# A change to a kernel

A Trainium2 kernel in Tile. Each change is traced through the code before it is run; then its result is given, and at the end why.

## The inputs

From the reference program:

~~~python
D_MODEL = 1024
BATCH = 1
SEQ = 512
DEPTH = 2
CHUNK = 64
N_META = 16
ROPE_THETA = 10000.0
EPS = 1e-6
A_HEADS = 4
A_DK = 128
A_DV = 128
A_CONV = 4
B_HEADS = 4
B_DH = 128
IDX_HEADS = 8
IDX_DIM = 64
TOPK_MAX = 256
TOPK_DIV = 4
Q_BLOCK = 64
D_FF = 2816
FFN_CONV = 3
A_WIDTH = A_HEADS * A_DV
B_WIDTH = B_HEADS * B_DH
IN_SPLITS = (A_HEADS * A_DK, A_HEADS * A_DK, A_WIDTH, A_WIDTH, A_HEADS, A_HEADS,
             B_WIDTH, B_DH, B_DH, IDX_HEADS * IDX_DIM, IDX_DIM, IDX_HEADS)
IN_COLS = sum(IN_SPLITS)
SPLIT_POINTS = tuple(int(c) for c in np.cumsum(IN_SPLITS)[:-1])
kernel_name = "hybrid_gdn_dsa_convffn_meta"
_drawn_inputs = setup_inputs
def setup_inputs(seed: int = 0) -> dict:
    key = jax.random.key(seed)
    ks = jax.random.split(key, 24)
    L, D = DEPTH, D_MODEL
    f32 = jnp.float32
    def nrm(k, shape, scale):
        return jax.random.normal(k, shape, f32) * scale
    def gain(k, shape):
        return 1.0 + nrm(k, shape, 0.02)
    a_init = jax.random.uniform(ks[5], (L, A_HEADS), f32, 1.0, 16.0)
    dt = jnp.exp(jax.random.uniform(ks[6], (L, A_HEADS), f32, math.log(1e-3), math.log(1e-1)))
    return {
        "x": nrm(ks[0], (BATCH, SEQ, D), 1.0),
        "meta_tokens": nrm(ks[1], (N_META, D), 0.5),
        "norm_mix": gain(ks[2], (L, D)),
        "w_in": nrm(ks[3], (L, D, IN_COLS), D ** -0.5),
        "conv_a": nrm(ks[4], (L, A_CONV, 2 * A_HEADS * A_DK + A_WIDTH), 0.5),
        "a_log": jnp.log(a_init),
        "dt_bias": dt + jnp.log(-jnp.expm1(-dt)),
        "a_out_norm": gain(ks[7], (L, A_DV)),
        "q_norm": gain(ks[8], (L, B_DH)),
        "k_norm": gain(ks[9], (L, B_DH)),
        "kidx_norm": gain(ks[10], (L, IDX_DIM)),
        "w_branch_a": nrm(ks[11], (L, A_WIDTH, D), A_WIDTH ** -0.5),
        "w_branch_b": nrm(ks[12], (L, B_WIDTH, D), B_WIDTH ** -0.5),
        "w_gate": nrm(ks[13], (L, D, 2 * D), D ** -0.5),
        "b_gate": nrm(ks[14], (L, 2 * D), 0.1),
        "w_out": nrm(ks[15], (L, D, D), D ** -0.5),
        "norm_ffn": gain(ks[16], (L, D)),
        "w_up": nrm(ks[17], (L, D, 2 * D_FF), D ** -0.5),
        "conv_ffn": nrm(ks[18], (L, FFN_CONV, D_FF), 0.5),
        "w_down": nrm(ks[19], (L, D_FF, D), D_FF ** -0.5),
    }
def setup_inputs(seed=0):
    import zlib
    import numpy as np
    out = dict(_drawn_inputs(seed))
    spreads = {}
    factors = {'a_out_norm': 5.133,
     'q_norm': 8.0,
     'k_norm': 8.0,
     'kidx_norm': 4.836,
     'b_gate': 2.824,
     'norm_ffn': 2.952}
    for name, (base, spread) in spreads.items():
        noise = np.random.default_rng([zlib.crc32(name.encode()), seed]).standard_normal(out[name].shape)
        drawn = base * np.exp(spread * noise) if base else spread * noise
        out[name] = __import__('jax').numpy.asarray(drawn.astype(out[name].dtype))
    for name, factor in factors.items():
        out[name] = (out[name] * factor).astype(out[name].dtype)
    return out
~~~

## The kernel

This version passes the check below. Parts that the changes do not touch are left out, as marked.

~~~python
import math
from contextlib import ExitStack
import numpy as np
import concourse.bacc as bacc
import concourse.bass as bass
import concourse.tile as tile
from concourse import mybir
from concourse.bass_utils import run_bass_kernel_spmd
F32 = mybir.dt.float32
F32R = mybir.dt.float32r
AF = mybir.ActivationFunctionType
ALU = mybir.AluOpType
PSUM = bass.MemoryType.PSUM
DRAM = bass.MemoryType.DRAM
L, D, T, NM, SEQ = 2, 1024, 528, 16, 512
KT = D // 128
FF = 2816
FT = FF // 128
EPS = 1e-6
BIG = 1e30
# ... lines 21 to 28 stand in the diff
C_MK = C_TRI + 192
C_LM = C_MK + 128
C_I64 = C_LM + 384
# ... lines 32 to 86 left out
        _trunk(es, tc, nc, a, dbg or (lambda *x: None))
def _trunk(es, tc, nc, a, dump):
    pool = lambda n, b, **k: es.enter_context(tc.tile_pool(name=n, bufs=b, **k))
# ... lines 90 to 102 stand in the diff
            return v
        names = "abcd"[:len(shape) - 1]
# ... lines 105 to 112 stand in the diff
    mneg = cst[:, C_PW:C_PW + 16]
    def cc(o, n):
# ... lines 115 to 130 stand in the diff
            self.x.append(x)
            if k == 0:
                S.activation(self.sq[:, t0:], hk[:, t0:], AF.Square)
            else:
# ... lines 135 to 142 stand in the diff
            for i in range(5):
                o = 0 if i == 0 else NM + 128 * (i - 1)
                PE.matmul(ps[:, i:i + 1], self.sq[:, o:o + 128], ones[:, :1], start=True, stop=True)
            ms = p1.tile([128, 5], F32, tag="ms", name="ms", bufs=2)
# ... lines 147 to 153 stand in the diff
                PE.matmul(o, st[:, i:i + 1].to_broadcast([128, 128]), ident[:, :n], start=True, stop=True)
            S.activation(rb[:, :400], b0, AF.Copy)
            S.activation(rb[:, 400:], b1, AF.Copy)
            self.st, self.rb = st, rb
    def weights(src, n):
        w = pw.tile([128, WC * 128], F32, tag="wst", name="wst", bufs=3)
        nc.sync.dma_start(w[:, :n], src)
        h = pw.tile([128, WC * 128], F32R, tag="wh", name="wh")
        lo = pw.tile([128, WC * 128], F32R, tag="wl", name="wl")
        S.activation(h[:, :n], w[:, :n], AF.Copy)
        V.tensor_tensor(lo[:, :n], w[:, :n], h[:, :n].bitcast(F32), op=sub)
        return h, lo
    def dense(src, kts, rhs, t0, n):
        ps = acc()
# ... lines 168 to 185 stand in the diff
        nonlocal hsrc
        vec = vecs[l]
        last = l == L - 1
        t0, hn = (12, 258) if last else (0, 264)
        X = nm.x
        def vc(o, n=1):
            return vec[:, o:o + n]
        Q = lambda i, shape, dt=F32, name=None: p1.tile(shape, dt, tag=f"Q{i}", name=name or f"Q{i}")
        def tokproj(src, cols, tts, banks):
            for kk in range(KT):
                h, lo = weights(src[:, kk * cols:(kk + 1) * cols], cols)
                for k in range(1):
                    for w, part in ((h, 0), (h, 1), (lo, 0)):
                        for tt, b in zip(tts, banks):
# ... lines 200 to 211 stand in the diff
        ca, sa, ci, si = rt(E_CA, 64), rt(E_SA, 64), rt(E_CI, 32), rt(E_SI, 32)
        et = Q(10, [128, 2112], name="etmp")
        tcq = et[:, 0:640].rearrange("p (t d) -> p t d", t=5)
        tsq = et[:, 640:1280].rearrange("p (t d) -> p t d", t=5)
        gq = lambda h: bc(vc(V_QN + 64 * h, 64)[:, None, :], [128, 5, 64])
        G.tensor_tensor(tcq[:, :, :64], ca, gq(0), op=mul)
        G.tensor_tensor(tcq[:, :, 64:], ca, gq(1), op=mul)
# ... lines 219 to 228 left out
        for tt in range(5):
# ... lines 230 to 236 left out
            jk = p2.tile([128, 128], F32, tag="junk", name="junk", bufs=2)
# ... lines 238 to 243 left out
        for tt in range(5):
# ... lines 245 to 247 left out
            V.scalar_tensor_tensor(kx, m[:, 80:208], kr[:, tt, 1:2], vc(V_KN, 128), op0=mul, op1=mul)
            h2 = lambda o, n: et[:, o:o + n].rearrange("p (a b) -> p a b", a=2)
            r1, r2 = h2(e0 + 128, 128), h2(e0 + 256, 128)
            kx2 = kx.rearrange("p (a b) -> p a b", a=2)
            V.tensor_tensor(r1, kx2, bc(ca[:, tt][:, None, :], [128, 2, 64]), op=mul)
            V.tensor_tensor(r2, kx2, bc(sa[:, tt][:, None, :], [128, 2, 64]), op=mul)
            ko = h2(e0 + 384, 128)
            V.tensor_tensor(ko[:, 0], r1[:, 0], r2[:, 1], op=sub)
            V.tensor_tensor(ko[:, 1], r1[:, 1], r2[:, 0], op=add)
            pt = sm([128, 128], "kTp")
            PE.transpose(pt, et[:, e0 + 384:e0 + 512], ident)
            if tt == 0:
                S.activation(kT[:, :NM], pt[:, :NM], AF.Copy)
            else:
                S.activation(kT[:, NM + 128 * (tt - 1):NM + 128 * tt], pt, AF.Copy)
# ... lines 263 to 265 left out
            V.scalar_tensor_tensor(ix, m[:, :64], kr[:, tt, 0:1], vc(V_KI, 64), op0=mul, op1=mul)
            ix2 = ix.rearrange("p (a b) -> p a b", a=2)
            q1, q2 = h2(e0 + 576, 64), h2(e0 + 640, 64)
            V.tensor_tensor(q1, ix2, bc(ci[:, tt][:, None, :], [128, 2, 32]), op=mul)
            V.tensor_tensor(q2, ix2, bc(si[:, tt][:, None, :], [128, 2, 32]), op=mul)
            io = et[:, e0 + 704:e0 + 832].rearrange("p (a b c) -> p a b c", a=2, b=2)
            V.tensor_tensor(io[:, :, 0], bc(q1[:, 0][:, None, :], [128, 2, 32]), bc(q2[:, 1][:, None, :], [128, 2, 32]), op=sub)
            V.tensor_tensor(io[:, :, 1], bc(q1[:, 1][:, None, :], [128, 2, 32]), bc(q2[:, 0][:, None, :], [128, 2, 32]), op=add)
            pt = sm([128, 128], "ikTp")
            PE.transpose(pt, et[:, e0 + 704:e0 + 832], ident)
            S.activation(ikT[:, 128 * (tt - 1):128 * tt], pt, AF.Copy)
# ... lines 277 to 283 stand in the diff
        def rope_heads(ps, nh, hd, tcs, tss, name):
            r1, r2 = rq[:, rq_n[0] % 2, 0], rq[:, rq_n[0] % 2, 1]
            rq_n[0] += 1
            f = lambda t: t.rearrange("p (h a d) -> p h a d", h=nh, a=2)
            x, y1, y2 = f(ps), f(r1), f(r2)
            for u in range(2):
                V.tensor_tensor(y1[:, :, u], x[:, :, u], bc(tcs[u][:, None, :], [128, nh, hd]), op=mul)
                V.tensor_tensor(y2[:, :, u], x[:, :, 1 - u], bc(tss[u][:, None, :], [128, nh, hd]), op=mul)
            V.tensor_tensor(y1[:, :, 0], y1[:, :, 0], y2[:, :, 0], op=sub)
            V.tensor_tensor(y1[:, :, 1], y1[:, :, 1], y2[:, :, 1], op=add)
            return r1
        iqTt = Q(5, [128, 3, 4, 128], name="iqT")
        iqT = [iqTt[:, i] for i in range(3)]
        for i in range(1, 4):
            tt = i + 1
            r = rope_heads(ib[i - 1], 8, 32, (ci[:, tt], ci[:, tt]), (si[:, tt], si[:, tt]), "iq")
            pt = sm([128, 4, 128], "iqTp")
            for j in range(4):
# ... lines 302 to 311 stand in the diff
        qss = p1.tile([128, 5, 4], F32, tag="qss", name="qss")
        mq = None
        for tt in tts:
            s = st[:, tt:tt + 1]
            jk = p2.tile([128, 128], F32, tag="junk", name="junk", bufs=2)
            for h in range(4):
                S.activation(jk[:, :128], qb[tt][:, 128 * h:128 * h + 128], AF.Square, scale=s,
                             accum_out=qss[:, tt, h:h + 1])
            V.tensor_scalar(qss[:, tt], qss[:, tt], 1.0 / 128, EPS, op0=mul, op1=add)
            G.tensor_tensor(qs[:, tt], qss[:, tt], mneg[:, :4], op=ALU.pow)
            V.tensor_scalar(qs[:, tt], qs[:, tt], s, 128 ** -0.5, op0=mul, op1=mul)
            r = rope_heads(qb[tt], 4, 64, (tcq[:, tt, :64], tcq[:, tt, 64:]), (tsq[:, tt, :64], tsq[:, tt, 64:]), "bq")
            if tt == 0:
                V.tensor_tensor(r.rearrange("p (h d) -> p h d", h=4), r.rearrange("p (h d) -> p h d", h=4),
                                bc(qs[:, 0, :, None], [128, 4, 128]), op=mul)
            pt = sm([128, 4, 128], "bqTp")
            for j in range(4):
                PE.transpose(pt[:, j], r[:, 128 * j:128 * j + 128], ident)
            if tt == 0:
                mq = p1.tile([128, 4, NM], F32, tag="mq", name="mq")
                S.activation(mq, pt[:, :, :NM], AF.Copy)
            else:
# ... lines 334 to 339 stand in the diff
        w = p1.tile([128, 5, 4], F32, tag="sw", name="sw")
        lw = p1.tile([128, 5, 4], F32, tag="slw", name="slw")
        gt = p1.tile([128, 5, 4], F32, tag="sg", name="sg")
        be = p1.tile([128, 5, 4], F32, tag="sbe", name="sbe")
        V.tensor_tensor(x, ab[:, :, 0:4], bc(vc(V_DT, 4)[:, None, :], [128, 5, 4]), op=add)
        V.scalar_tensor_tensor(ax, x, -1.0, x, op0=mul, op1=mx)
        S.activation(u, ax, AF.Exp, scale=-1.0)
        V.tensor_scalar(w, u, 1.0, None, op0=add)
        S.activation(lw, w, AF.Ln)
        V.tensor_scalar(ax, w, -1.0, None, op0=add)
        V.tensor_tensor(u, u, ax, op=sub)
        V.reciprocal(w, w)
        V.tensor_tensor(u, u, w, op=mul)
        V.tensor_tensor(lw, lw, u, op=add)
        V.scalar_tensor_tensor(lw, x, 0.0, lw, op0=mx, op1=add)
# ... lines 355 to 358 left out
        V.tensor_scalar(be, be, 0.5, 0.5, op0=mul, op1=add)
# ... lines 360 to 362 left out
        for kind, (off, rhs) in enumerate(((E_TRI, gt), (E_TOT, gt), (E_SEL, be))):
# ... lines 364 to 368 left out
        for kind in range(3):
            for hh in range(2):
                r = slice(64 * hh, 64 * hh + 64)
                V.tensor_copy(dk[r, kind, 0], dps[r, kind, 0, 2 * hh:2 * hh + 2])
                V.tensor_copy(dk[r, kind, 1:].rearrange("p (a c) h -> p c a h", c=2),
                              dps[r, kind, 1:3].rearrange("p c (a h) -> p c a h", h=4)[:, :, :, 2 * hh:2 * hh + 2])
        gc, bet = dk[:, 0], dk[:, 2]
        egl = p1.tile([128, 9, 4], F32, tag="egl", name="egl")
        S.activation(egl[:, 0], dps[:, 1, 0, :4], AF.Exp)
        S.activation(egl[:, 1:].rearrange("p (a c) h -> p c a h", c=2),
                     dps[:, 1, 1:3].rearrange("p c (a h) -> p c a h", h=4), AF.Exp)
        ekt = p1.tile([128, 9, 2], F32, tag="ekt", name="ekt")
# ... lines 381 to 424 stand in the diff
        aon = p1.tile([128, 1], F32, tag="aon", name="aon")
        V.tensor_scalar(aon, vc(V_AON), 0.5, None, op0=mul)
        state = [None]
        def gdn(tok, tt, chunks, levels):
            g = len(chunks)
            c0 = chunks[0]
            n = NM if tt == 0 else 64 * g
            gi = grp[0]
            grp[0] += 1
            def part(t, o, names, **k):
                m = int(np.prod(list(k.values())))
                return t[:, o:o + m].rearrange("p (%s) -> p %s" % (names, names), **k)
# ... lines 437 to 450 stand in the diff
                    PE.transpose(tk[:, c, hp], flat(kqc(c, hp)[:, 0:2]), ident)
                    PE.transpose(tv[:, c, hp], flat(vac(c, hp)), ident)
                    PE.transpose(tq[:, c, hp], flat(kqc(c, hp)[:, 2:4]), ident)
                    jk = p2.tile([128, 128], F32, tag="junk", name="junk", bufs=2)
                    S.activation(jk[:, :128], tk[:, c, hp], AF.Square, accum_out=ssq[:, 0, c, hp:hp + 1])
                    S.activation(jk[:, :128], tq[:, c, hp], AF.Square, accum_out=ssq[:, 1, c, hp:hp + 1])
            V.tensor_scalar(ssq, ssq, 0.25, EPS, op0=mul, op1=add)
            rr = p2.tile([128, 2, g, 2], F32, tag="rr", name="rr")
            G.tensor_tensor(rr, ssq, mneg[:, :4 * g].rearrange("p (a b c) -> p a b c", a=2, b=g), op=ALU.pow)
            rk, rq = rr[:, 0], rr[:, 1]
            sk = p2.tile([128, g, 2], F32, tag="sk", name="sk")
            V.tensor_tensor(sk, ssq[:, 0], rk, op=mul)
# ... lines 463 to 482 stand in the diff
                V.tensor_tensor(ks[:, :, hp, 1], x[:, :, 3], eg[:, :, hp, 0], op=mul)
                V.tensor_tensor(ks[:, :, hp, 2], x[:, :, 2], eg[:, :, hp, 1], op=mul)
            E = part(gt10, 512 * (gi % 2), "a b c d", a=2, b=g, c=2, d=64)
            d = E[:, 1]
            for hh in range(2):
                r = slice(64 * hh, 64 * hh + 64)
                V.tensor_tensor(d[r], gb[r, :, :, hh], bc(gc[r, c0:c0 + g, :, None], [64, g, 2, 64]), op=sub)
            V.tensor_scalar(E[:, 0], d, -1.0, 0.0, op0=mul, op1=mn)
            V.tensor_scalar(d, d, 0.0, None, op0=mn)
            S.activation(E, E, AF.Exp)
# ... lines 493 to 518 stand in the diff
                        r = slice(64 * hh, 64 * hh + 64)
                        if fin:
                            PE.matmul(p[r, ch], Tm[r, ch], W[r, ch], start=True, stop=True)
                        else:
                            PE.matmul(p[r, ch], W[r, ch], Tm[r, ch], start=True, stop=True)
                if fin:
                    V.tensor_tensor(U, U, p, op=sub)
                else:
                    V.tensor_tensor(Tm, Tm, p, op=sub)
                    V.transpose(U, Tm)
            ub = p2.tile([128, g, 2, 64], F32, tag="ub", name="ub", bufs=2)
            V.tensor_tensor(ub.rearrange("p c h s -> p (c h) s"), U, bc(bpf[:, :, None], [128, 2 * g, 64]), op=mul)
# ... lines 531 to 537 stand in the diff
                        PE.matmul(pa[:, h], flat(ks[:, c, hp, 2 * hh:2 * hh + 2]), s0[:, h], start=(h == 0), stop=False, skip_group_check=True)
                    r_ = p2.tile([128, 2, 128], F32, tag="r", name="r", bufs=1)
                    for hh in range(2):
                        r = slice(64 * hh, 64 * hh + 64)
# ... lines 542 to 548 stand in the diff
                        PE.matmul(py[r, hp], ub[r, c, hp], r_[r, hp], start=True, stop=True)
                y = p2.tile([128, 2, 128], F32, tag="y", name="y", bufs=1)
                S.activation(y, py, AF.Copy)
                for hp in range(2):
                    for hh in range(2):
                        r = slice(64 * hh, 64 * hh + 64)
                        o = slice(64 - 64 * hh, 128 - 64 * hh)
                        PE.matmul(pa[o, 2 * hh + hp], E[r, 1, c, hp], y[r, hp],
                                  start=(s0 is None and hp == 0), stop=True, skip_group_check=True)
                if c0 + c < 8:
# ... lines 559 to 565 stand in the diff
                            h = 2 * hh + hp
                            if s0 is None:
                                V.tensor_copy(s1[:, h], pd[:, hp])
                            else:
                                V.scalar_tensor_tensor(s1[:, h], s0[:, h], egl[:, c0 + c, h:h + 1], pd[:, hp], op0=mul, op1=add)
# ... lines 571 to 575 left out
            for c in range(g):
                for hp in range(2):
                    jk = p2.tile([128, 128], F32, tag="junk", name="junk", bufs=2)
# ... lines 579 to 583 left out
            V.tensor_scalar(oss, oss, 1.0 / 128, EPS, op0=mul, op1=add)
            fo = p2.tile([128, g, 2], F32, tag="fo", name="fo")
# ... lines 586 to 592 stand in the diff
            for hh in range(2):
# ... lines 594 to 600 stand in the diff
            gdn(NM + 128 * p, p + 1, [1 + 2 * p, 2 + 2 * p], 5)
        dump(f"oA{l}", oA)
        masks = [cc(C_M0, 144)]
        for i in range(1, 4):
            n = 128 * (i + 1)
            mk = p1.tile([128, NM + n], F32, tag=f"mk{i}", name=f"mk{i}")
            sc = mk[:, NM:]
            for h in range(8):
                r = slice(64 * (h % 2), 64 * (h % 2) + 64)
                ps = sm([128, n], "isc")
# ... lines 611 to 628 left out
        ps = sm([64, NM], "mlog")
# ... lines 630 to 633 left out
        S.activation(pm, ps, AF.Exp, bias=nb[:, 0:1], accum_out=nb[:, 1:2])
        V.reciprocal(nb[:, 2:3], nb[:, 1:2])
        V.tensor_scalar(pm, pm, nb[:, 2:3], None, op0=mul)
        pt = sm([NM, 64], "mpT")
# ... lines 638 to 640 left out
        po = sm([128, 4, NM], "mo")
        PE.matmul(po, vt[:NM, 0], pts.rearrange("p (h t) -> p h t", h=4), start=True, stop=True)
        S.activation(oB[:, :, :NM], po, AF.Copy)
        for i in range(4):
# ... lines 645 to 650 left out
            for h in range(4):
                for j, (x0, x1) in enumerate(parts):
                    ps = sm([128, x1 - x0], "logit")
                    PE.matmul(ps, bqT[:, i, 128 * h:128 * h + 128], kT[:, x0:x1], start=True, stop=True)
                    V.tensor_tensor_reduce(Pt[:, h, x0:x1], ps, masks[i][:, x0:x1], 1.0, -3e38, op0=add, op1=mx,
                                           accum_out=mxs[:, j, h:h + 1])
# ... lines 657 to 659 left out
            for h in range(4):
                S.activation(Pt[:, h, :n], Pt[:, h, :n], AF.Exp, scale=qs[:, i + 1, h:h + 1], bias=nb[:, h:h + 1],
                             accum_out=sums[:, h:h + 1])
# ... lines 663 to 665 left out
            po = sm([128, 4, 128], "oBT")
            for j in range(i + 2):
                x0, m = (0, NM) if j == 0 else (NM + 128 * (j - 1), 128)
                pt = sm([m, 4, 128], "PTp")
# ... lines 670 to 676 left out
                PE.matmul(po, vt[:m, j], pts[:m], start=(j == 0), stop=(j == i + 1))
            S.activation(oB[:, :, NM + 128 * i:NM + 128 * i + 128], po, AF.Copy)
        dump(f"oB{l}", oB)
        hb = p1.tile([128, 16], F32, tag="hb", name="hb")
        V.tensor_scalar(hb, vc(V_BG, 16), 0.5, None, op0=mul)
        tg = []
# ... lines 683 to 689 stand in the diff
            nc.gpsimd.dma_start(t[:, t0:], gg[:, t0:])
            tg.append(t)
        def split(o, q0, name):
            hl = [Q(q0 + i, [128, 4, T], F32R, name=name + "hl"[i]) for i in range(2)]
            for h in range(4):
                S.activation(hl[0][:, h, t0:], o[:, h, t0:], AF.Copy)
                V.tensor_tensor(hl[1][:, h, t0:], o[:, h, t0:], hl[0][:, h, t0:].bitcast(F32), op=sub)
            return hl
        def reload(t, tag):
            s = p2.tile([128, T], F32, tag=tag, name=tag, bufs=2 if tag == "gl" else 1)
# ... lines 700 to 702 left out
        oBs = split(oB, 6, "oB")
        for m in range(8):
# ... lines 705 to 711 stand in the diff
        Y = []
        oAs = split(oA, 0, "oA")
        for m in range(8):
            g = reload(tg[m], "gl")
# ... lines 716 to 722 stand in the diff
            x = yt[:, m % 2]
# ... lines 724 to 736 stand in the diff
            nf.feed(m, hk, t0)
            dump(f"h1_{l}_{m}", hk)
        return nf, h1, t0, hn
    def ffn(l, nf, h1, t0, hn):
        vec = vecs[l]
        last = l == L - 1
        X = nf.x
        Yf = []
        for j in range(FT):
            if j % 2 == 0:
                yt = p1.tile([128, 2, 2, T], F32R, tag=f"Q{j // 2}", name=f"F{j // 2}")
            y = yt[:, j % 2]
            ps = dense(a["w_up"][l, 2 * j], KT, lambda k, part: X[k][:, part], t0, hn)
            if j == 0:
                nf.stats(t0)
# ... lines 752 to 758 stand in the diff
            for i in range(1, 3):
                V.scalar_tensor_tensor(cv[:, t0:], cs[:, t0 + i:i + T], vec[:, cw + i:cw + i + 1], cv[:, t0:], op0=mul, op1=add)
            th = p2.tile([128, T], F32, tag="th", name="th", bufs=2)
            S.activation(th[:, t0:], cv[:, t0:], AF.Tanh, scale=0.5)
# ... lines 763 to 780 stand in the diff
                t = dr.tile([128, T], F32, name=f"g{l}_{m}")
                nc.gpsimd.dma_start(t, hk)
                h2.append(t)
# ... lines 784 to 799 stand in the diff
    f = lambda n: np.ascontiguousarray(np.asarray(inputs[n]))
    h0 = np.concatenate([f("meta_tokens"), f("x")[0]], 0).T
    out = {"h0": h0.reshape(KT, 128, T).transpose(1, 0, 2)}
    out["cst"], out["early"] = _consts()
    def ptok(w):
        return w.reshape(L, KT, 128, -1).transpose(0, 2, 1, 3).reshape(L, 128, -1)
# ... lines 806 to 818 left out
    u = pfeat(f("w_up"))
    out["w_up"] = np.stack([u[:, :FT], u[:, FT:]], 2).reshape(L, 2 * FT, 128, D)
# ... lines 821 to 828 stand in the diff
    vec[:, :, V_AON] = f("a_out_norm")
    for o, n in ((V_QN, "q_norm"), (V_KN, "k_norm"), (V_KI, "kidx_norm"), (V_ALOG, "a_log"), (V_DT, "dt_bias")):
        t = f(n)
        vec[:, :, o:o + t.shape[1]] = t[:, None, :]
    out["vec"] = vec
    return {k: np.ascontiguousarray(v, dtype=np.float32) for k, v in out.items()}
# ... lines 835 to 844 left out
~~~

## The check

Each version is built for the chip and then run in the instruction-level simulator with its race detector on. The run must end, and the outputs must be finite and agree with the reference within bounds. A version can fail by a data race, a semaphore race, a deadlock, NaN or inf, wrong values, a read of memory that it has not written, or a refusal by the build. The simulator fills memory that was never written with NaN and refuses most reads of bytes that still belong to an earlier tile. Tile gives a tile its slot at its first write; tiles of one tag take their slots in the order in which the code first writes them, while other ready work may be reordered; a deadlock over slots is found when the kernel is built. The race detector takes semaphore waits and drains, with what follows from them, as order. Queue order serves between TensorE's matmuls and transposes, except in the row-tile case below; on another engine it does not order a compute instruction's write after an earlier compute instruction's read, whatever the distance. It also counts as data races, when nothing orders them, two engines on one PSUM bank and 32-partition quadrant, reads included; two matmuls from different row tiles of one tiling mode into one bank and quadrant; and two Pool instructions in which different Q7 cores both read or both write the same 16 partitions, the cores being counted from each operand's start partition. A wait on an engine's compute instruction covers its earlier compute instructions. Most reads of SBUF or PSUM bytes last written under another tensor's name are refused, padding included.

## Change 1, to the kernel above

~~~diff
--- before.py
+++ after.py
@@ -21,8 +21,8 @@
 WC = 4
 SEL = -3e38
 INV = -2e38
-V_NMIX, V_NFFN, V_CONVA, V_CONVF, V_BG, V_AON = 0, 8, 16, 64, 130, 146
-V_QN, V_KN, V_KI, V_ALOG, V_DT, V_END = 147, 275, 403, 467, 471, 475
+V_CONVA, V_CONVF, V_BG, V_AON = 0, 48, 114, 130
+V_QN, V_KN, V_KI, V_ALOG, V_DT, V_END = 131, 259, 387, 451, 455, 459
 C_ID = 0
 C_ONE = 128
 C_TRI = 256
@@ -90,13 +90,14 @@
     p1 = pool("p1", 1)
     pw = pool("pw", 2)
     p2 = pool("p2", 2)
-    acc_p = pool("acc", 2, space=PSUM)
-    sm_p = pool("sm", 4, space=PSUM)
+    acc_p = pool("acc", 3, space=PSUM)
+    g_p = pool("gp", 3, space=PSUM)
+    x_p = pool("xp", 2, space=PSUM)
     dr = pool("dr", 1, space=DRAM)
     V, S, G, PE = nc.vector, nc.scalar, nc.gpsimd, nc.tensor
     mul, add, sub, mx, mn = ALU.mult, ALU.add, ALU.subtract, ALU.max, ALU.min
-    def sm(shape, name="sm"):
-        t = sm_p.tile([128, 512], F32, tag="sm", name=name)
+    def sm(shape, name="sm", tag="x"):
+        t = {"x": x_p, "g": g_p, "acc": acc_p}[tag].tile([128, 512], F32, tag=tag, name=name)
         n = int(np.prod(shape[1:]))
         v = t[:shape[0], :n]
         if len(shape) == 2:
@@ -105,8 +106,9 @@
         return v.rearrange("p (%s) -> p %s" % (" ".join(names), " ".join(names)),
                            **{k: s for k, s in zip(names, shape[1:])})
     def acc():
-        return acc_p.tile([128, 2, 512], F32, tag="acc", name="acc")
+        return [acc_p.tile([128, 512], F32, tag="acc", name="acc") for _ in range(2)]
     cst = p1.tile([128, C_END], F32, name="cst")
+    gains = p1.tile([128, 16 * L], F32, name="gains")
     hsrc = [a["h0"][:, k, :] for k in range(KT)]
     ident = cst[:, C_ID:C_ID + 128]
     ones = cst[:, C_ONE:C_ONE + 128]
@@ -115,16 +117,16 @@
         return cst[:, o:o + n]
     vecs = []
     def load_vec(l):
-        v = p1.tile([128, V_END], F32, tag="vec", name=f"vec{l}", bufs=2)
+        v = p1.tile([128, V_END], F32, tag="vec", name=f"vec{l}")
         nc.scalar.dma_start(v, a["vec"][l])
         vecs.append(v)
     class Norm:
-        def __init__(self, l, off, name):
-            self.l, self.off, self.name = l, off, name
+        def __init__(self, l, which):
+            self.off = 16 * l + 8 * which
             self.x = []
             self.sq = p1.tile([128, T], F32, tag="sqacc", name="sqacc")
         def feed(self, k, hk, t0=0):
-            g = vecs[self.l][:, self.off + k:self.off + k + 1]
+            g = gains[:, self.off + k:self.off + k + 1]
             x = p1.tile([128, 2, T], F32R, tag=f"X{k}", name=f"X{k}")
             S.activation(x[:, 0, t0:], hk[:, t0:], AF.Copy, scale=g)
             V.scalar_tensor_tensor(x[:, 1, t0:], hk[:, t0:], g, x[:, 0, t0:].bitcast(F32), op0=mul, op1=sub)
@@ -135,8 +137,8 @@
                 t = p2.tile([128, T], F32, tag="th", name="sqt", bufs=2)
                 S.activation(t[:, t0:], hk[:, t0:], AF.Square)
                 V.tensor_tensor(self.sq[:, t0:], self.sq[:, t0:], t[:, t0:], op=add)
-        def stats(self, t0=0):
-            ps = sm([128, 5], "nps")
+        def stats(self, t0=0, tag="x"):
+            ps = sm([128, 5], "nps", tag)
             st = p1.tile([128, 5], F32, tag="st", name="st", bufs=2)
             if t0:
                 V.memset(self.sq[:, :t0], 1.0)
@@ -147,7 +149,7 @@
             V.tensor_scalar(ms, ps, 1.0 / D, EPS, op0=mul, op1=add)
             G.tensor_tensor(st, ms, mneg[:, :5], op=ALU.pow)
             rb = p1.tile([128, T], F32, tag="rb", name="rb")
-            b0, b1 = sm([128, 400], "rbp"), sm([128, 128], "rbp")
+            b0, b1 = sm([128, 400], "rbp", tag), sm([128, 128], "rbp", tag)
             for i in range(5):
                 n = NM if i == 0 else 128
                 o = b1 if i == 4 else b0[:, 0 if i == 0 else NM + 128 * (i - 1):][:, :n]
@@ -168,18 +170,15 @@
         for k0 in range(0, kts, WC):
             kn = min(WC, kts - k0)
             h, lo = weights(src[:, k0 * 128:(k0 + kn) * 128], kn * 128)
-            for k in range(kn):
-                kk = k0 + k
-                ws = slice(k * 128, k * 128 + 128)
-                for w, part in ((h, 0), (h, 1), (lo, 0)):
-                    x = rhs(kk, part)
-                    for j in range(2):
-                        PE.matmul(ps[:, j, :n], w[:, ws], x[:, t0 + j * n:t0 + (j + 1) * n],
-                                  start=(kk == 0 and w is h and part == 0),
-                                  stop=(kk == kts - 1 and w is lo))
-        return ps[:, :, :n]
-    def v2(ap, t0, n):
-        return ap[:, t0:t0 + 2 * n].rearrange("p (a b) -> p a b", a=2)
+            for j in range(2):
+                for k in range(kn):
+                    kk = k0 + k
+                    ws = slice(k * 128, k * 128 + 128)
+                    for w, part in ((h, 0), (h, 1), (lo, 0)):
+                        x = rhs(kk, part)
+                        PE.matmul(ps[j][:, :n], w[:, ws], x[:, t0 + j * n:t0 + (j + 1) * n],
+                                  start=(kk == 0 and w is h and part == 0), stop=(kk == kts - 1 and w is lo))
+        return [(ps[j][:, :n], slice(t0 + j * n, t0 + (j + 1) * n)) for j in range(2)]
     def bc(ap, shape):
         return ap.to_broadcast(shape)
     def layer(l, nm):
@@ -200,12 +199,47 @@
                             o = 0 if tt == 0 else NM + 128 * (tt - 1)
                             PE.matmul(b, X[kk][:, part, o:o + 128], w[:, k * cols:(k + 1) * cols],
                                       start=(kk == 0 and w is h and part == 0), stop=(kk == KT - 1 and w is lo))
-        a0, a1 = acc(), acc()
-        mb = [sm([128, 336], "misc0")] + [t[:, j, :336] for t in (a0, a1) for j in range(2)]
+        banks = lambda n, m, name: [sm([128, n], f"{name}{i}", "g" if i < 3 else "x") for i in range(m)]
+        mb = banks(336, 5, "misc")
         tokproj(a["w_misc"][l], 336, range(5), mb)
-        nm.stats()
+        nm.stats(0, "acc")
         st, rb = nm.st, nm.rb
         dump(f"st{l}", st)
+        kq = [Q(i, [128, 8, 4, 64], name=f"kq{i}") for i in range(2)]
+        va = Q(2, [128, 2, 8, 2, 64], name="va")
+        kq0 = p1.tile([128, 2, 4, 64], F32, tag="kq0", name="kq0")
+        va0 = p1.tile([128, 2, 2, 64], F32, tag="va0", name="va0")
+        G.memset(kq0, 0.0)
+        G.memset(va0, 0.0)
+        za = Q(3, [128, 4, T], name="za")
+        def aproj(h):
+            hh, hp = h // 2, h % 2
+            for kind in range(4):
+                ps = dense(a["w_a"][l, 4 * kind + h], KT, lambda k, part: X[k][:, part], 0, 264)
+                cs = p2.tile([128, T + 3], F32, tag="cs", name="cs", bufs=2)
+                th = p2.tile([128, T], F32, tag="th", name="th", bufs=2)
+                if kind < 3:
+                    G.memset(cs[:, :3], 0.0)
+                for p, t in ps:
+                    V.tensor_tensor(cs[:, 3 + t.start:3 + t.stop], p, rb[:, t], op=mul)
+                if kind < 3:
+                    cv = p2.tile([128, T], F32, tag="cv", name="cv", bufs=2)
+                    cw = V_CONVA + 4 * (4 * kind + h)
+                    S.activation(cv, cs[:, 0:T], AF.Copy, scale=vc(cw))
+                    for i in range(1, 4):
+                        V.scalar_tensor_tensor(cv, cs[:, i:i + T], vc(cw + i), cv, op0=mul, op1=add)
+                else:
+                    cv = cs[:, 3:3 + T]
+                S.activation(th, cv, AF.Tanh, scale=0.5)
+                if kind == 3:
+                    V.scalar_tensor_tensor(za[:, h], th, 1.0, cv, op0=add, op1=mul)
+                else:
+                    d0, d1 = ((kq0[:, hp, 3 - hh], kq[hp][:, :, 3 - hh]), (kq0[:, hp, hh], kq[hp][:, :, hh]),
+                              (va0[:, hp, hh], va[:, hp, :, hh]))[kind]
+                    V.scalar_tensor_tensor(d0[:, :NM], th[:, :NM], 1.0, cv[:, :NM], op0=add, op1=mul)
+                    c8 = lambda t: t[:, NM:].rearrange("p (c t) -> p c t", c=8)
+                    V.scalar_tensor_tensor(d1, c8(th), 1.0, c8(cv), op0=add, op1=mul)
+        aproj(0)
         ec = Q(9, [128, E_END], name="early")
         nc.scalar.dma_start(ec, a["early"])
         rt = lambda o, d: ec[:, o:o + 5 * d].rearrange("p (t d) -> p t d", t=5)
@@ -277,7 +311,7 @@
         dump(f"kT{l}", kT)
         dump(f"ikT{l}", ikT)
         dump(f"vt{l}", vt)
-        ib = [sm([128, 512], f"iq{i}") for i in range(3)]
+        ib = banks(512, 3, "iq")
         tokproj(a["w_iq"][l], 512, (2, 3, 4), ib)
         rq = Q(7, [128, 2, 2, 512], name="rq")
         rq_n = [0]
@@ -302,10 +336,9 @@
                 PE.transpose(pt[:, j], r[:, 128 * j:128 * j + 128], ident)
             S.activation(iqT[i - 1], pt, AF.Copy)
         dump(f"iqT{l}", iqT[0])
-        a0, a1 = acc(), acc()
+        aproj(1)
         tts = range(5)
-        qb = {tt: v for tt, v in zip(range(1, 5), [t[:, j] for t in (a0, a1) for j in range(2)])}
-        qb[0] = sm([128, 512], "bq0")
+        qb = banks(512, 5, "bq")
         tokproj(a["w_bq"][l], 512, tts, [qb[tt] for tt in tts])
         bqT = Q(6, [128, 4, 512], name="bqT")
         qs = p1.tile([128, 5, 4], F32, tag="qs", name="qs")
@@ -334,6 +367,8 @@
                 S.activation(bqT[:, tt - 1].rearrange("p (h t) -> p h t", h=4), pt, AF.Copy)
         dump(f"bqT{l}", bqT)
         dump(f"qs{l}", qs)
+        aproj(2)
+        aproj(3)
         x = p1.tile([128, 5, 4], F32, tag="sx", name="sx")
         ax = p1.tile([128, 5, 4], F32, tag="sax", name="sax")
         u = p1.tile([128, 5, 4], F32, tag="su", name="su")
@@ -381,44 +416,8 @@
         V.tensor_tensor(ekt, dk[:, 1], dk[:, 0], op=sub)
         V.tensor_scalar(ekt, ekt, 0.0, None, op0=mn)
         S.activation(ekt, ekt, AF.Exp)
-        kq = [Q(i, [128, 8, 4, 64], name=f"kq{i}") for i in range(2)]
-        va = Q(2, [128, 2, 8, 2, 64], name="va")
-        kq0 = p1.tile([128, 2, 4, 64], F32, tag="kq0", name="kq0")
-        va0 = p1.tile([128, 2, 2, 64], F32, tag="va0", name="va0")
-        G.memset(kq0, 0.0)
-        G.memset(va0, 0.0)
-        za = Q(3, [128, 4, T], name="za")
-        for h in range(4):
-            hh, hp = h // 2, h % 2
-            for kind in range(4):
-                ps = dense(a["w_a"][l, 4 * kind + h], KT, lambda k, part: X[k][:, part], 0, 264)
-                cs = p2.tile([128, T + 3], F32, tag="cs", name="cs", bufs=2)
-                th = p2.tile([128, T], F32, tag="th", name="th", bufs=2)
-                if kind < 3:
-                    G.memset(cs[:, :3], 0.0)
-                V.tensor_tensor(v2(cs, 3, 264), ps, v2(rb, 0, 264), op=mul)
-                if kind < 3:
-                    cv = p2.tile([128, T], F32, tag="cv", name="cv", bufs=2)
-                    cw = V_CONVA + 4 * (4 * kind + h)
-                    S.activation(cv, cs[:, 0:T], AF.Copy, scale=vc(cw))
-                    for i in range(1, 4):
-                        V.scalar_tensor_tensor(cv, cs[:, i:i + T], vc(cw + i), cv, op0=mul, op1=add)
-                else:
-                    cv = cs[:, 3:3 + T]
-                S.activation(th, cv, AF.Tanh, scale=0.5)
-                if kind == 3:
-                    V.scalar_tensor_tensor(za[:, h], th, 1.0, cv, op0=add, op1=mul)
-                else:
-                    d0, d1 = ((kq0[:, hp, 3 - hh], kq[hp][:, :, 3 - hh]), (kq0[:, hp, hh], kq[hp][:, :, hh]),
-                              (va0[:, hp, hh], va[:, hp, :, hh]))[kind]
-                    V.scalar_tensor_tensor(d0[:, :NM], th[:, :NM], 1.0, cv[:, :NM], op0=add, op1=mul)
-                    c8 = lambda t: t[:, NM:].rearrange("p (c t) -> p c t", c=8)
-                    V.scalar_tensor_tensor(d1, c8(th), 1.0, c8(cv), op0=add, op1=mul)
-        dump(f"kq{l}", kq[0])
-        dump(f"va{l}", va)
-        dump(f"za{l}", za)
-        oA = Q(4, [128, 4, T], name="oA")
-        gt8 = Q(8, [128, 2048], name="gt8")
+        oA = za
+        gt8 = [Q(i, [128, 2048], name=f"gt{i}") for i in (8, 4)]
         gt9 = Q(9, [128, 2048], name="gt9")
         gt10 = Q(10, [128, 2048], name="gt10")
         grp = [0]
@@ -437,14 +436,14 @@
             kqc = lambda c, hp: kq0[:, hp] if tt == 0 else kq[hp][:, c0 - 1 + c]
             vac = lambda c, hp: va0[:, hp] if tt == 0 else va[:, hp, c0 - 1 + c]
             flat = lambda t: t.rearrange("p a b -> p (a b)")
-            pk = sm([128, g, 2, 2, 64], "kkqk")
+            pk = sm([128, g, 2, 2, 64], "kkqk", "g")
             for c in range(g):
                 for hp in range(2):
                     for hh in range(2):
                         x = kqc(c, hp)
                         PE.matmul(pk[64 * hh:64 * hh + 64, c, hp], x[:, hh], x[:, 0::3] if hh == 0 else x[:, 1:3],
                                   start=True, stop=True)
-            tk, tv, tq = (sm([128, g, 2, 128], nme) for nme in ("tk", "tv", "tq"))
+            tk, tv, tq = (sm([128, g, 2, 128], nme, "g") for nme in ("tk", "tv", "tq"))
             ssq = p2.tile([128, 2, g, 2], F32, tag="ssq", name="ssq")
             for c in range(g):
                 for hp in range(2):
@@ -463,20 +462,20 @@
             bp = p2.tile([128, g, 2], F32, tag="bp", name="bp")
             V.scalar_tensor_tensor(bp, rk, 0.25, rk, op0=mul, op1=mul)
             V.tensor_tensor(bp, bp, bet[:, c0:c0 + g], op=mul)
-            kt_ = part(gt8, 1024, "a b c", a=g, b=2, c=128)
+            kt_ = part(gt8[gi % 2], 1024, "a b c", a=g, b=2, c=128)
             V.tensor_tensor(kt_, tk, bc(ekt[:, c0:c0 + g, :, None], [128, g, 2, 128]), op=mul)
-            vv = part(gt8, 1536, "a b c", a=g, b=2, c=128)
+            vv = part(gt8[gi % 2], 1536, "a b c", a=g, b=2, c=128)
             V.tensor_tensor(vv, tv, bc(sk[:, :, :, None], [128, g, 2, 128]), op=mul)
             R = part(gt9, 0, "a b c d", a=g, b=2, c=2, d=64)
             for c in range(g):
                 tri = cc(C_TRI + 64 * (0 if tt == 0 else c + 1), 64)
                 G.tensor_tensor(R[:, c], bc(tri[:, None, None, :], [128, 2, 2, 64]),
                                 bc(gt[:, tt].rearrange("p (b a) -> p a b", a=2)[:, :, :, None], [128, 2, 2, 64]), op=mul)
-            gb = sm([128, g, 2, 2, 64], "gb")
+            gb = sm([128, g, 2, 2, 64], "gb", "g")
             PE.matmul(gb, ones, R, start=True, stop=True)
             eg = part(gt9, 512, "a b c d", a=g, b=2, c=2, d=64)
             S.activation(eg, gb, AF.Exp)
-            ks = part(gt8, 0, "a b c d", a=g, b=2, c=4, d=64)
+            ks = part(gt8[gi % 2], 0, "a b c d", a=g, b=2, c=4, d=64)
             for hp in range(2):
                 x = kq0[:, hp:hp + 1] if tt == 0 else kq[hp][:, c0 - 1:c0 - 1 + g]
                 V.tensor_tensor(ks[:, :, hp, 0::3], x[:, :, 0:2], eg[:, :, hp], op=mul)
@@ -493,26 +492,26 @@
             e3 = E.rearrange("p k c h s -> p k (c h) s")
             V.tensor_tensor(e3, e3, bc(cc(C_MK, 128).rearrange("p (k s) -> p k s", k=2)[:, :, None, :], [128, 2, 2 * g, 64]), op=mul)
             V.tensor_tensor(e3, e3, pk.rearrange("p c h k s -> p k (c h) s"), op=mul)
-            M = p2.tile([128, 2 * g, 64], F32, tag="M", name="M", bufs=1)
+            M = part(gt9, 1536 + 256 * (gi % 2), "a b", a=2 * g, b=64)
             bpf = bp.rearrange("p c h -> p (c h)")
             V.tensor_tensor(M, e3[:, 0], bc(bpf[:, :, None], [128, 2 * g, 64]), op=mul)
             lm = lambda i: bc(cc(C_LM + 64 * i, 64)[:, None, :], [128, 2 * g, 64])
-            Tm = p2.tile([128, 2 * g, 64], F32, tag="T", name="T", bufs=1)
+            Tm = p2.tile([128, 2 * g, 64], F32, tag="T", name="T", bufs=2)
             G.tensor_tensor(Tm, M, lm(0), op=mul)
             V.tensor_tensor(Tm, bc(cc(C_I64, 64)[:, None, :], [128, 2 * g, 64]), Tm, op=sub)
-            U = p2.tile([128, 2 * g, 64], F32, tag="U", name="U", bufs=1)
+            U = p2.tile([128, 2 * g, 64], F32, tag="U", name="U", bufs=2)
             V.transpose(U, Tm)
             for lv in range(1, levels + 1):
-                Ml = p2.tile([128, 2 * g, 64], F32, tag="Ml", name="Ml", bufs=1)
+                Ml = p2.tile([128, 2 * g, 64], F32, tag="Ml", name="Ml", bufs=2)
                 G.tensor_tensor(Ml, M, lm(lv), op=mul)
-                p = sm([128, 2 * g, 64], "vps")
+                p = sm([128, 2 * g, 64], "vps", "g")
                 for ch in range(2 * g):
                     for hh in range(2):
                         r = slice(64 * hh, 64 * hh + 64)
                         PE.matmul(p[r, ch], Ml[r, ch], U[r, ch], start=True, stop=True)
-                W = p2.tile([128, 2 * g, 64], F32, tag="W", name="W", bufs=1)
+                W = p2.tile([128, 2 * g, 64], F32, tag="W", name="W", bufs=2)
                 S.activation(W, p, AF.Copy)
-                p = sm([128, 2 * g, 64], "tps")
+                p = sm([128, 2 * g, 64], "tps", "g")
                 fin = lv == levels
                 for ch in range(2 * g):
                     for hh in range(2):
@@ -531,7 +530,7 @@
             osb = part(gt9, 1024, "a b c", a=g, b=2, c=128)
             for c in range(g):
                 s0 = state[0]
-                pa = sm([128, 4, 128], "scan")
+                pa = sm([128, 4, 128], "scan", "g")
                 if s0 is not None:
                     for h in range(4):
                         hh, hp = h // 2, h % 2
@@ -542,7 +541,7 @@
                         V.tensor_tensor(r_[r], vv[r, c], pa[r, 2 * hh:2 * hh + 2], op=sub)
                 else:
                     r_ = vv[:, c]
-                py = sm([128, 2, 128], "y")
+                py = sm([128, 2, 128], "y", "g")
                 for hp in range(2):
                     for hh in range(2):
                         r = slice(64 * hh, 64 * hh + 64)
@@ -559,7 +558,7 @@
                     s1 = part(gt10, 1024 + 512 * ((c0 + c) % 2), "a b", a=4, b=128)
                     for hh in range(2):
                         r = slice(64 * hh, 64 * hh + 64)
-                        pd = sm([128, 2, 128], "dS")
+                        pd = sm([128, 2, 128], "dS", "g")
                         for hp in range(2):
                             PE.matmul(pd[:, hp], kt_[r, c, hp], y[r, hp], start=True, stop=True)
                         for hp in range(2):
@@ -586,7 +585,7 @@
             G.tensor_tensor(fo, oss, mneg[:, :2 * g].rearrange("p (a b) -> p a b", a=g), op=ALU.pow)
             V.tensor_tensor(fo, fo, fq, op=mul)
             V.tensor_tensor(osb, osb, bc(fo[:, :, :, None], [128, g, 2, 128]), op=mul)
-            po = sm([128, g, 2, 2, 64], "oT")
+            po = sm([128, g, 2, 2, 64], "oT", "g")
             for c in range(g):
                 for hp in range(2):
                     PE.transpose(po[:, c, hp], osb[:, c, hp], ident)
@@ -594,7 +593,7 @@
                 for c in range(g):
                     m = min(n, 64)
                     ts = slice(tok + 64 * c, tok + 64 * c + m)
-                    V.scalar_tensor_tensor(oA[:, 2 * hh:2 * hh + 2, ts], po[:, c, :, 1 - hh, :m], aon,
+                    V.scalar_tensor_tensor(za[:, 2 * hh:2 * hh + 2, ts], po[:, c, :, 1 - hh, :m], aon,
                                            za[:, 2 * hh:2 * hh + 2, ts], op0=mul, op1=mul)
         gdn(0, 0, [0], 3)
         for p in range(4):
@@ -683,7 +682,8 @@
         for m in range(16):
             ps = dense(a["w_gate"][l, m], KT, lambda k, part: X[k][:, part], t0, hn)
             gu = p2.tile([128, T], F32, tag="cv", name="gu", bufs=2)
-            V.tensor_tensor(v2(gu, t0, hn), ps, v2(rb, t0, hn), op=mul)
+            for p, t in ps:
+                V.tensor_tensor(gu[:, t], p, rb[:, t], op=mul)
             gg = p2.tile([128, T], F32, tag="th", name="gg", bufs=2)
             S.activation(gg[:, t0:], gu[:, t0:], AF.Tanh, scale=0.5, bias=hb[:, m:m + 1])
             t = dr.tile([128, T], F32, name=f"tg{l}_{m}")
@@ -705,7 +705,8 @@
             g = reload(tg[8 + m], "gl")
             ps = dense(a["w_br_b"][l, m], 4, lambda k, part: oBs[part][:, k], t0, hn)
             y = p2.tile([128, T], F32, tag="cv", name="yb", bufs=2)
-            V.scalar_tensor_tensor(v2(y, t0, hn), v2(g, t0, hn), 1.0, ps, op0=add, op1=mul)
+            for p, t in ps:
+                V.scalar_tensor_tensor(y[:, t], g[:, t], 1.0, p, op0=add, op1=mul)
             t = dr.tile([128, T], F32, name=f"yb{l}_{m}")
             nc.gpsimd.dma_start(t[:, t0:], y[:, t0:])
             yb.append(t)
@@ -716,7 +717,8 @@
             y2 = reload(yb[m], "yl")
             ps = dense(a["w_br_a"][l, m], 4, lambda k, part: oAs[part][:, k], t0, hn)
             y = p2.tile([128, T], F32, tag="cv", name="ya", bufs=2)
-            V.scalar_tensor_tensor(v2(y, t0, hn), v2(g, t0, hn), 1.0, ps, op0=add, op1=mul)
+            for p, t in ps:
+                V.scalar_tensor_tensor(y[:, t], g[:, t], 1.0, p, op0=add, op1=mul)
             V.tensor_tensor(y[:, t0:], y[:, t0:], y2[:, t0:], op=add)
             if m % 2 == 0:
                 yt = Q((2, 3, 8, 9)[m // 2], [128, 2, 2, T], F32R, name="Y")
@@ -724,13 +726,14 @@
             S.activation(x[:, 0, t0:], y[:, t0:], AF.Copy)
             V.tensor_tensor(x[:, 1, t0:], y[:, t0:], x[:, 0, t0:].bitcast(F32), op=sub)
             Y.append(x)
-        nf = Norm(l, V_NFFN, "ffn")
+        nf = Norm(l, 1)
         h1 = []
         for m in range(8):
             hk = p2.tile([128, T], F32, tag="hk", name="hk", bufs=2)
             nc.gpsimd.dma_start(hk[:, t0:], hsrc[m][:, t0:])
             ps = dense(a["w_out"][l, m], KT, lambda k, part: Y[k][:, part], t0, hn)
-            V.scalar_tensor_tensor(v2(hk, t0, hn), ps, 0.5, v2(hk, t0, hn), op0=mul, op1=add)
+            for p, t in ps:
+                V.scalar_tensor_tensor(hk[:, t], p, 0.5, hk[:, t], op0=mul, op1=add)
             t = dr.tile([128, T], F32, name=f"h{l}_{m}")
             nc.gpsimd.dma_start(t[:, t0:], hk[:, t0:])
             h1.append(t)
@@ -752,7 +755,8 @@
             rb = nf.rb
             cs = p2.tile([128, T + 3], F32, tag="cs", name="cs", bufs=2)
             G.memset(cs[:, t0:t0 + 2], 0.0)
-            V.tensor_tensor(v2(cs, t0 + 2, hn), ps, v2(rb, t0, hn), op=mul)
+            for p, t in ps:
+                V.tensor_tensor(cs[:, 2 + t.start:2 + t.stop], p, rb[:, t], op=mul)
             cv = p2.tile([128, T], F32, tag="cv", name="cv", bufs=2)
             cw = V_CONVF + 3 * j
             S.activation(cv[:, t0:], cs[:, t0:T], AF.Copy, scale=vec[:, cw:cw + 1])
@@ -763,18 +767,20 @@
             V.scalar_tensor_tensor(cv[:, t0:], th[:, t0:], 1.0, cv[:, t0:], op0=add, op1=mul)
             ps = dense(a["w_up"][l, 2 * j + 1], KT, lambda k, part: X[k][:, part], t0, hn)
             uu = p2.tile([128, T], F32, tag="gl", name="uu", bufs=2)
-            V.tensor_tensor(v2(uu, t0, hn), ps, v2(rb, t0, hn), op=mul)
+            for p, t in ps:
+                V.tensor_tensor(uu[:, t], p, rb[:, t], op=mul)
             V.tensor_tensor(uu[:, t0:], uu[:, t0:], cv[:, t0:], op=mul)
             S.activation(y[:, 0, t0:], uu[:, t0:], AF.Copy)
             V.tensor_tensor(y[:, 1, t0:], uu[:, t0:], y[:, 0, t0:].bitcast(F32), op=sub)
             Yf.append(y)
-        nn = None if last else Norm(l + 1, V_NMIX, "mix")
+        nn = None if last else Norm(l + 1, 0)
         h2 = []
         for m in range(8):
             hk = p2.tile([128, T], F32, tag="hk", name="hk", bufs=2)
             nc.gpsimd.dma_start(hk[:, t0:], h1[m][:, t0:])
             ps = dense(a["w_down"][l, m], FT, lambda k, part: Yf[k][:, part], t0, hn)
-            V.scalar_tensor_tensor(v2(hk, t0, hn), ps, 0.5, v2(hk, t0, hn), op0=mul, op1=add)
+            for p, t in ps:
+                V.scalar_tensor_tensor(hk[:, t], p, 0.5, hk[:, t], op0=mul, op1=add)
             if last:
                 nc.gpsimd.dma_start(a["out"][:, m], hk[:, NM:])
             else:
@@ -784,16 +790,17 @@
                 nn.feed(m, hk)
                 dump(f"h2_{l}_{m}", hk)
         return nn, h2
+    nc.scalar.dma_start(gains, a["gains"])
     nc.scalar.dma_start(cst, a["cst"])
     load_vec(0)
-    nm = Norm(0, V_NMIX, "mix")
+    nm = Norm(0, 0)
     for k in range(KT):
         hk = p2.tile([128, T], F32, tag="hk", name="hk", bufs=2)
         nc.sync.dma_start(hk, hsrc[k])
         nm.feed(k, hk)
     for l in range(L):
-        if l + 1 < L:
-            load_vec(l + 1)
+        if l:
+            load_vec(l)
         nf, h1, t0, hn = layer(l, nm)
         nm, hsrc = ffn(l, nf, h1, t0, hn)
 def pack(inputs):
@@ -821,8 +828,7 @@
     out["w_down"] = pfeat(f("w_down"))
     vec = np.zeros((L, 128, V_END), np.float32)
     fm = lambda t: t.reshape(L, -1, 128).transpose(0, 2, 1)
-    vec[:, :, V_NMIX:V_NMIX + 8] = fm(f("norm_mix"))
-    vec[:, :, V_NFFN:V_NFFN + 8] = fm(f("norm_ffn"))
+    out["gains"] = np.stack([fm(f("norm_mix")), fm(f("norm_ffn"))], 1).transpose(2, 0, 1, 3).reshape(128, 16 * L)
     vec[:, :, V_CONVA:V_CONVA + 48] = f("conv_a").reshape(L, 4, 12, 128).transpose(0, 3, 2, 1).reshape(L, 128, 48)
     vec[:, :, V_CONVF:V_CONVF + 66] = f("conv_ffn").reshape(L, 3, FT, 128).transpose(0, 3, 2, 1).reshape(L, 128, 66)
     vec[:, :, V_BG:V_BG + 16] = fm(f("b_gate"))
~~~

### Trace

1. The diff, in order.
 - Constants: `V_NMIX`, `V_NFFN` go; the other `V_*` shift by 16, `V_END` 475 to 459.
 - Pools: PSUM becomes `acc` 3, `gp` 3, `xp` 2 one-bank slots; `sm` gains a `tag` (default "x"); `acc()` returns two one-bank tiles.
 - `gains` tile [128, 32]; `vec` falls to one slot; `Norm` reads `gains`; `stats` takes a tag.
 - `dense`: j loop outside k, returns (tile, slice) pairs; `v2` goes.
 - `layer`: `banks()` hands out "g" for i<3, else "x"; `misc`, `iq`, `bq` use it; `aproj(h)` moves the w_a work early and spreads it.
 - `oA = za`; `gt8` is a pair (tags Q8, Q4); gdn's PSUM tiles go to tag "g"; M moves into gt9; Tm, U, Ml, W get two slots.
 - Consumers of `dense` loop over `(p, t)`; `load_vec(l)` moves to the start of layer l; `pack` adds `gains`.

2. Constants and packing. CONVA 0..47, CONVF 48..113, BG 114..129, AON 130, QN 131..258, KN 259..386, KI 387..450, ALOG 451, DT 455, end 459. No overlap. `gains`: stack gives [L, 2, 128, 8]; transpose(2,0,1,3) gives [128, L, 2, 8]; column 16*l + 8*which + k matches `self.off + k`. The DMA into `gains` is issued before the first `feed`. Whether `a["gains"]` is declared lies in left-out lines. Closed on the printed lines.

3. PSUM sum: 3+3+2 one-bank slots, 8 of the 8 banks the Trainium skill gives per partition. It fits exactly.

4. `dense`. For j=0 and chunk k0=0, `start` fires at kk=0, w is h, part 0; each j has its own bank, so neither start clears the other's bits. With three `acc` slots, the first tile of the next call can begin while two drain. In `stats(0, "acc")` three tiles nps, rbp, rbp pass through three slots; each is read by V or S without needing a later one. Closed.

5. `misc`: misc0..2 take all "g", misc3 and misc4 take both "x" slots. In the tt loop `pt = sm([128, 128], "kTp")` asks for "x", the tag of misc3 and misc4. Can misc3 or misc4 be released before kTp of tt=0? `kx` and `ix` for tt=3, 4 are V work on `m` into `et` at `e0`. If e0 alternates, `kx` of tt=3 waits only for V's r1, r2 of tt=1, which read the old kx, not for a transpose. `kx` and `ix` can therefore be taken ahead of the transposes. The readers of misc3 and misc4 lie in left-out lines. No cycle is visible here.

6. `iq`: three tiles, all "g". The transposes `iqTp` use "x", whose holders are by then kTp and ikTp tiles, each freed by its own S copy. `rope_heads` uses halves 0, 1, 0 of `rq`; rope for i=3 waits for transposes of i=1, which have an "x" slot. No hold-and-wait. Closed. After this `rq_n[0]` is 3.

7. `bq`: `qb = banks(512, 5, "bq")` puts bq0, bq1, bq2 in "g" and bq3, bq4 in "x". `tokproj` writes all five, interleaved over kk, so all five slots are held when it ends. Then per tt: `r = rope_heads(qb[tt], ...)`, then `pt = sm([128, 4, 128], "bqTp")`, an "x" tile first written by `PE.transpose(pt[:, j], r[...], ident)`.
 - tt=0: rq_n=3, half 1; rope reads bq0. bqTp(0) needs an "x" slot. Both are held by bq3 and bq4.
 - Does anything free bq3 before that? Its last readers are in rope for tt=3: `V.tensor_tensor(y1[:, :, u], x[:, :, u], ...)`, x being the PSUM view. It writes y1 in half (3+3)%2 = 0.
 - Half 0 was written for tt=1 (rq_n=4) and is read by the transposes into bqTp(1). The write for tt=3 must follow those reads of the same bytes of `rq`.
 - bqTp(1) is an "x" tile first written after bqTp(0).
 - bq4: rope for tt=4 uses half 1 after tt=2, whose rope itself follows tt=0's transposes into bqTp(0).

8. Is there an escape? Tile may move ready work ahead, but the chain is made of data dependences and slot order, not queue position: bqTp(0) waits for bq3 or bq4; bq3 waits for rope(3); rope(3) waits for transposes(1); those wait for bqTp(1), hence for bqTp(0). The bq4 arm closes likewise through rope(4), transposes(2) and bqTp(2). `rq` is one tile with two halves, and the r1, r2 views are fixed, so no rename exists. Before the change bq1..bq4 lay in acc banks and bq0 in one of four `sm` slots, leaving three for bqTp. The cycle stands.

9. gdn, second place. pk, tk, tv hold the three "g" slots, and tq is the fourth. For g=2 tk is freed only after its squares at four (c, hp); each `jk` (tag junk, 2 slots) is also written by the tq square, so jk(1,0) needs jk(0,0) released, which needs tq. tv waits for `sk`, from `V.tensor_scalar(ssq, ...)`, which waits for the tq squares. pk waits for E, from gb, a "g" tile behind tq. A second cycle. With g=1 there are only two jk tiles and tk can free its slot through `kt_`.

10. Other places, briefly. `oA = za`: the final op writes za where it reads the same elements, elementwise, and later tokens are untouched. `gt8[1]` takes tag Q4, formerly oA's. M at gt9 1536..2047 with gi%2 parity stays clear of osb at 1024..1535. `split(oA, 0)` reads za under Q3 before Y takes Q3. No fault seen.

11. Weighing. Two slot cycles appear, on every schedule: first bqTp against bq3 and bq4 in "x", then tq in "g". A slot deadlock is found at the build, before any run could show values or races. The forecast is a deadlock at the bq transposes of layer 0.

Verdict before the run: it deadlocks (chance of passing: 4 in 100).

### Result

The version deadlocked.

~~~text
DeadlockException: Deadlock detected!
Tile kq0_11084 (needed by I-11086, InstMemset from kernel.py::212) is waiting for a slot of tag 'kq0' (without tag= or offset=, a tile's tag is its name) of pool 'p1' (bufs=1); all of that tag's slots are held by kq0_340.
Tile va0_11085 (needed by I-11087, InstMemset from kernel.py::213) is waiting for a slot of tag 'va0' (without tag= or offset=, a tile's tag is its name) of pool 'p1' (bufs=1); all of that tag's slots are held by va0_341.
Tile vec1_10886 (needed by I-10887, InstDMACopy from kernel.py::121) is waiting for a slot of tag 'vec' of pool 'p1' (bufs=1); all of that tag's slots are held by vec0_79.
Tile hk_5854 (needed by I-5855, InstDMACopy from kernel.py::733) is waiting for a slot of tag 'hk' (without tag= or offset=, a tile's tag is its name) of pool 'p2' (bufs=2); all of that tag's slots are held by hk_5708, hk_5780.
Tile gt9_2136 (needed by I-2171, InstTensorTensor from kernel.py::472) is waiting for a slot of tag 'Q9' of pool 'p1' (bufs=1); all of that tag's slots are held by early_638.
Tile bqTp_1408 (needed by I-1409, InstMatmult from kernel.py::362) is waiting for a slot of tag 'x' of pool 'xp' (bufs=2); all of that tag's slots are held by bq3_1220, bq4_1221.
Tile tv_2146 (needed by I-2150, InstMatmult from kernel.py::451) is waiting for a slot of tag 'g' of pool 'gp' (bufs=3); all of that tag's slots are held by bq2_1219, kkqk_2140, tk_2145.
Tile cs_6664 (needed by I-6665, InstMemset from kernel.py::757) is waiting for a slot of tag 'cs' (without tag= or offset=, a tile's tag is its name) of pool 'p2' (bufs=2); all of that tag's slots are held by cs_6381, cs_6522.
Tile gl_5123 (needed by I-5124, InstDMACopy from kernel.py::700) is waiting for a slot of tag 'gl' (without tag= or offset=, a tile's tag is its name) of pool 'p2' (bufs=2); all of that tag's slots are held by gl_5045, gl_5084.
[cut]
~~~

## Trying a fix

Steps 7 and 8 found it: bqTp_1408 waits in `x` behind bq3_1220 and bq4_1221; the message also shows tv_2146 waiting in `g` behind bq2_1219. The cut message does not reach step 9's later tq cycle. `acc` serves bqTp; finishing tk's squares before tq lets tk leave.

~~~diff
--- before.py
+++ after.py
@@ -358,5 +358,5 @@
                 V.tensor_tensor(r.rearrange("p (h d) -> p h d", h=4), r.rearrange("p (h d) -> p h d", h=4),
                                 bc(qs[:, 0, :, None], [128, 4, 128]), op=mul)
-            pt = sm([128, 4, 128], "bqTp")
+            pt = sm([128, 4, 128], "bqTp", "acc")
             for j in range(4):
                 PE.transpose(pt[:, j], r[:, 128 * j:128 * j + 128], ident)
@@ -450,7 +450,10 @@
                     PE.transpose(tk[:, c, hp], flat(kqc(c, hp)[:, 0:2]), ident)
                     PE.transpose(tv[:, c, hp], flat(vac(c, hp)), ident)
+                    jk = p2.tile([128, 128], F32, tag="junk", name="junk", bufs=2)
+                    S.activation(jk[:, :128], tk[:, c, hp], AF.Square, accum_out=ssq[:, 0, c, hp:hp + 1])
+            for c in range(g):
+                for hp in range(2):
                     PE.transpose(tq[:, c, hp], flat(kqc(c, hp)[:, 2:4]), ident)
                     jk = p2.tile([128, 128], F32, tag="junk", name="junk", bufs=2)
-                    S.activation(jk[:, :128], tk[:, c, hp], AF.Square, accum_out=ssq[:, 0, c, hp:hp + 1])
                     S.activation(jk[:, :128], tq[:, c, hp], AF.Square, accum_out=ssq[:, 1, c, hp:hp + 1])
             V.tensor_scalar(ssq, ssq, 0.25, EPS, op0=mul, op1=add)
~~~

The `acc` slots are drained by `aproj(1)` without any bq tile, so each bqTp gets a bank and its copy frees it. In `gdn`, tk's four squares and `kt_` need nothing from tq, so tq inherits tk's bank. Eight PSUM banks remain the total. The risks are a further slot cycle in the left-out attention lines, the two-slot `x` pool, and the SBUF total with the doubled tiles; a pass is more likely than not. Chance of passing: 74 in 100.

The patched version passed the check.

The patched version passed, which confirms that the two hunks together leave no slot cycle; it was not run on a chip. The patch cures the fault for the check and keeps the three pools. It adds some order: in `acc`, the first banks of `aproj(2)` now stand behind the bqTp tiles, and tq's transposes follow tk's. No run tested the bqTp hunk without the `gdn` hunk, so the need for the latter rests on the code.

## Why change 1 failed

The deciding rule is that of the check: Tile gives a tile its slot at its first write and takes the tiles of one tag in code order. So bqTp, later in tag "x" than bq3 and bq4, waits while they hold both slots, and their release waits for bqTp through `rq`. Before the change the bq banks of tt=1 to 4 lay in `acc`, and only bq0 shared the four `sm` slots with bqTp. In `gdn` those same four slots held pk, tk, tv and tq together; `gp` has three.

On a chip. The build stops while the instructions are being ordered, so no program exists and nothing reaches a chip.

The trace in hindsight. Steps 7 and 8 decided it, and the message bears them out. Step 9's own state is not the one that the message shows: in the message tv still waits, behind bq2, whose release follows rope(2) and so, by step 7, the transposes into bqTp(0). Its cycle, with tq as fourth tile, follows from the code for g=2, but no run shows it separately, so step 11's "Two slot cycles appear, on every schedule" is shown by a run only for the first. Step 5 rested on left-out lines; since bq3 and bq4 hold both "x" slots in the message, misc3 and misc4 had been released by then. Its condition "If e0 alternates" does not fit the printed widths: beyond tcq and tsq, 832 of the 2112 columns of `et` remain, and one block reaches to `e0 + 832`. Its claim that `kx` and `ix` can be taken ahead of the transposes was therefore not shown.

To carry over. When tiles are moved into smaller tagged pools, list the tiles of each tag that stay full together, and check that the scratch tile needed to drain them, including through a rotating buffer such as `rq`, can get a slot that none of them holds.
